# A change to a kernel

A Trainium2 kernel in Tile. Each change is traced through the code before it is run; then its result is given, and at the end why.

## The inputs

From the reference program:

~~~python
D_MODEL = 1024
BATCH = 1
SEQ = 1024
DEPTH = 2
N_MIXERS = 2
N_MLA_LAYERS = (DEPTH + 1) // 2
N_DIFF_LAYERS = DEPTH // 2
MLA_NOPE = 128
MLA_ROPE = 64
MLA_V = 128
MLA_HEADS = D_MODEL // MLA_V
MLA_Q_LORA = 384
MLA_KV_LORA = 256
MLA_ROPE_THETA = 10000.0
DIFF_HEAD_DIM = 64
DIFF_HEADS = D_MODEL // (2 * DIFF_HEAD_DIM)
DIFF_ROT_DIM = DIFF_HEAD_DIM // 4
ROPE_THETA = 500000.0
D_FF = 4 * D_MODEL
Q_BLOCK = 128
DEEPNORM_ALPHA = (2 * DEPTH) ** 0.25
DEEPNORM_BETA = (8 * DEPTH) ** -0.25
LN_EPS = 1e-5
RMS_EPS = 1e-6
kernel_name = "hybrid_mla_diffattn_deepnorm"
_drawn_inputs = setup_inputs
def setup_inputs(seed: int = 0) -> dict:
    key = jax.random.key(seed)
    ks = jax.random.split(key, 24)
    f32 = jnp.float32
    nrm = lambda k, shape, scale: jax.random.normal(k, shape, f32) * scale
    na, nd, L = N_MLA_LAYERS, N_DIFF_LAYERS, DEPTH
    x = jax.random.normal(ks[0], (BATCH, SEQ, D_MODEL), f32)
    offsets = jax.random.randint(ks[1], (BATCH, 1), 0, 4096, dtype=jnp.int32)
    positions = (jnp.arange(SEQ, dtype=jnp.int32)[None, :] + offsets).astype(jnp.int32)
    return {
        "x": x,
        "positions": positions,
        "ln_mix_g": 1.0 + nrm(ks[2], (L, D_MODEL), 0.02),
        "ln_mix_b": nrm(ks[3], (L, D_MODEL), 0.02),
        "mla_w_dq": nrm(ks[4], (na, D_MODEL, MLA_Q_LORA), D_MODEL ** -0.5),
        "mla_q_norm": 1.0 + nrm(ks[5], (na, MLA_Q_LORA), 0.02),
        "mla_w_uq": nrm(ks[6], (na, MLA_Q_LORA, MLA_HEADS * (MLA_NOPE + MLA_ROPE)), MLA_Q_LORA ** -0.5),
        "mla_w_dkv": nrm(ks[7], (na, D_MODEL, MLA_KV_LORA + MLA_ROPE), D_MODEL ** -0.5),
        "mla_kv_norm": 1.0 + nrm(ks[8], (na, MLA_KV_LORA), 0.02),
        "mla_w_ukv": nrm(ks[9], (na, MLA_KV_LORA, MLA_HEADS * (MLA_NOPE + MLA_V)), MLA_KV_LORA ** -0.5),
        "mla_w_o": nrm(ks[10], (na, MLA_HEADS * MLA_V, D_MODEL), DEEPNORM_BETA * (MLA_HEADS * MLA_V) ** -0.5),
        "diff_w_qkv": nrm(ks[11], (nd, D_MODEL, 3 * DIFF_HEADS * 2 * DIFF_HEAD_DIM), D_MODEL ** -0.5),
        "diff_lambda_q1": nrm(ks[12], (nd, DIFF_HEAD_DIM), 0.1),
        "diff_lambda_k1": nrm(ks[13], (nd, DIFF_HEAD_DIM), 0.1),
        "diff_lambda_q2": nrm(ks[14], (nd, DIFF_HEAD_DIM), 0.1),
        "diff_lambda_k2": nrm(ks[15], (nd, DIFF_HEAD_DIM), 0.1),
        "diff_subln": 1.0 + nrm(ks[16], (nd, 2 * DIFF_HEAD_DIM), 0.02),
        "diff_w_o": nrm(ks[17], (nd, DIFF_HEADS * 2 * DIFF_HEAD_DIM, D_MODEL), DEEPNORM_BETA * D_MODEL ** -0.5),
        "ln_ffn_g": 1.0 + nrm(ks[18], (L, D_MODEL), 0.02),
        "ln_ffn_b": nrm(ks[19], (L, D_MODEL), 0.02),
        "ffn_w_up": nrm(ks[20], (L, D_MODEL, D_FF), D_MODEL ** -0.5),
        "ffn_w_down": nrm(ks[21], (L, D_FF, D_MODEL), DEEPNORM_BETA * D_FF ** -0.5),
    }
def setup_inputs(seed=0):
    import zlib
    import numpy as np
    out = dict(_drawn_inputs(seed))
    spreads = {}
    factors = {'mla_q_norm': 8.0,
     'mla_kv_norm': 8.0,
     'diff_lambda_q1': 3.893,
     'diff_lambda_q2': 8.0,
     'diff_lambda_k2': 3.407,
     'diff_subln': 65.557}
    for name, (base, spread) in spreads.items():
        noise = np.random.default_rng([zlib.crc32(name.encode()), seed]).standard_normal(out[name].shape)
        drawn = base * np.exp(spread * noise) if base else spread * noise
        out[name] = __import__('jax').numpy.asarray(drawn.astype(out[name].dtype))
    for name, factor in factors.items():
        out[name] = (out[name] * factor).astype(out[name].dtype)
    return out
~~~

## The kernel

This version passes the check below. Parts that the changes do not touch are left out, as marked.

~~~python
import math
from contextlib import ExitStack
import numpy as np
import concourse.bass as bass
import concourse.tile as tile
from concourse import mybir
from concourse.masks import make_identity
from concourse._compat import with_exitstack
F32 = mybir.dt.float32
F32R = mybir.dt.float32r
BF16 = mybir.dt.bfloat16
F16 = mybir.dt.float16
I32 = mybir.dt.int32
AF = mybir.ActivationFunctionType
ALU = mybir.AluOpType
AX = mybir.AxisListType
DRAM = bass.MemoryType.DRAM
PSUM = bass.MemoryType.PSUM
P = 128
S = 1024
D = 1024
NT = S // P
KT = D // P
H = 8
DFF = 4096
NF = DFF // P
QL = 384
KVL = 256
RP = 64
MLA_SCALE = (128 + 64) ** -0.5
DIFF_SCALE = 64 ** -0.5
ALPHA = 4 ** 0.25
LAMBDA_INIT = 0.8 - 0.6 * math.exp(-0.3)
LN_EPS = 1e-5
RMS_EPS = 1e-6
NEG = -1e30
MAGIC = 12582912.0
P_SCALE = 2.0 ** 15
MLA_LEAD = 0.35
MLA_LAG = 1
DIFF_LEAD = 0.5
DIFF_LAG = 1
TWO_PI_PARTS = []
_rest = 2 * math.pi
for _ in range(3):
    _e = math.floor(math.log2(_rest)) - 7
    _c = math.floor(_rest / 2.0 ** _e) * 2.0 ** _e
    TWO_PI_PARTS.append(_c)
    _rest -= _c
TWO_PI_PARTS.append(float(np.float32(_rest)))
PI_IN = 3.1415925
def inv_freq_table():
    cols = []
    for d, theta in ((64, 10000.0), (16, 500000.0)):
        e = -(np.arange(0, d, 2, dtype=np.float32) / np.float32(d))
        cols.append((np.float64(theta) ** e.astype(np.float64)).astype(np.float32))
    return np.concatenate(cols)[None, :]
@with_exitstack
def trunk(ctx: ExitStack, tc: tile.TileContext, a: dict, inv_freq: bass.AP, out: bass.AP):
    nc = tc.nc
    ctx.enter_context(nc.allow_non_contiguous_dma(reason="weight column blocks"))
    def pool(name, bufs=1, **kw):
        return tc.tile_pool(name=name, bufs=bufs, **kw)
    def phase_pool(stack, name, bufs=1, side="left"):
        return stack.enter_context(pool(name, bufs, side=side, reuse_waits="tile"))
    cp = ctx.enter_context(pool("const"))
    xtp = ctx.enter_context(pool("xt", 8))
    wp = ctx.enter_context(pool("w"))
    sm = ctx.enter_context(pool("small", 4))
    dram = ctx.enter_context(pool("dram", 1, space=DRAM))
    ps = ctx.enter_context(pool("ps", 2, space=PSUM))
    def ps_wide(name):
        return ps.tile([P, 1024], F32, tag="s", name=name)
    def ps_tp(name):
        return ps.tile([P, 512], F32, tag="tp", name=name)
    def ps_mm(name):
        return ps.tile([P, 512], F32, tag="mm", name=name)
    def f(t):
        return t.bitcast(F32)
    ident = cp.tile([P, P], F32, name="ident")
    make_identity(nc, ident)
    ident_r = cp.tile([P, P], F32R, name="ident_r")
    nc.vector.tensor_copy(out=ident_r, in_=ident)
    ident_b = cp.tile([P, P], BF16, name="ident_b")
    nc.vector.tensor_copy(out=ident_b, in_=ident)
    mask_b = cp.tile([P, P], BF16, name="mask_b")
    nc.gpsimd.memset(mask_b, 0.0)
    nc.gpsimd.affine_select(
        out=mask_b, in_=mask_b, pattern=[[-1, P]], compare_op=ALU.is_ge, fill=NEG, base=0, channel_multiplier=1
    )
    def consts(name, values):
        t = cp.tile([P, len(values)], F32, name=name)
        for n, v in enumerate(values):
            nc.vector.memset(t[:, n : n + 1], v)
        return t
    eps_t = consts("eps_t", [LN_EPS, RMS_EPS])
    def bcast(src, n, name, p_, tag):
        t = p_.tile([P, n], F32, name=name, tag=tag)
        nc.gpsimd.dma_start(out=t, in_=src.to_broadcast([P, n]))
        return t
    def split(hi, lo, src, scale=None):
        nc.scalar.copy(out=hi, in_=src)
        nc.vector.tensor_tensor(out=lo, in0=src, in1=f(hi), op=ALU.subtract)
    def rstd_of(ssq, inv_n, eps, name):
        y = sm.tile([P, 1], F32, tag="rs_y", name=f"y_{name}")
        r = sm.tile([P, 1], F32, tag="rs_r", name=f"r_{name}")
        t = sm.tile([P, 1], F32, tag="rs_t", name=f"t_{name}")
        nc.vector.tensor_scalar(out=y, in0=ssq, scalar1=inv_n, scalar2=eps, op0=ALU.mult, op1=ALU.add)
        nc.scalar.activation(t, y, AF.Ln)
        nc.scalar.activation(r, t, AF.Exp, scale=-0.5)
        nc.vector.scalar_tensor_tensor(out=t, in0=r, scalar=y, in1=r, op0=ALU.mult, op1=ALU.mult)
        nc.vector.tensor_scalar(out=t, in0=t, scalar1=-0.5, scalar2=1.5, op0=ALU.mult, op1=ALU.add)
        nc.vector.tensor_tensor(out=r, in0=r, in1=t, op=ALU.mult)
        return r
    def load_split(src, dims, name, hi=None, lo=None, p_=None, tag="ws", bufs=6):
        raw = wp.tile([P] + dims, F32, tag="raw", name=f"{name}_raw", bufs=3)
        if isinstance(src, list):
            for n, part in enumerate(src):
                nc.sync.dma_start(out=raw[:, n], in_=part)
        else:
            nc.sync.dma_start(out=raw, in_=src)
        if hi is None:
            hi = p_.tile([P] + dims, F32R, tag=tag, name=f"{name}_hi", bufs=bufs)
            lo = p_.tile([P] + dims, F32R, tag=tag, name=f"{name}_lo", bufs=bufs)
        split(hi, lo, raw)
        return hi, lo
    def mm3(dst, terms, first=True, last=True):
        n = len(terms)
        for m, (l, r) in enumerate(terms):
            nc.tensor.matmul(dst, l, r, start=first and m == 0, stop=last and m == n - 1)
    def p3(lh, ll, rh, rl):
        return [(lh, rh), (lh, rl), (ll, rh)]
    def new_xt(c, nm):
        return [
            [xtp.tile([P, 4, 512], F32R, tag="xt", name=f"xt_{nm}{c}{hf}{w}") for w in "hl"] for hf in range(2)
        ]
    def transpose_in(src, xt_c, ii, nm):
        for hf in range(2):
            pt = ps_tp(f"tp_{nm}{hf}").rearrange("p (k q) -> p k q", k=4)
            for k in range(4):
                kk = hf * 4 + k
                nc.tensor.transpose(out=pt[:, k, :], in_=src[:, kk * P : (kk + 1) * P], identity=ident)
            hi, lo = xt_c[hf]
            split(hi[:, :, ii * P : (ii + 1) * P], lo[:, :, ii * P : (ii + 1) * P], pt)
    def xs(xt, kk, i0, n):
        c = i0 // 512
        hi, lo = xt[c][kk // 4]
        o = i0 % 512
        return hi[:, kk % 4, o : o + n], lo[:, kk % 4, o : o + n]
    def residual(xrow, y, scale, nm):
        n = sm.tile([P, 1], F32, tag="rsum", name=f"rsum_{nm}")
        nc.vector.scalar_tensor_tensor(
            out=xrow, in0=xrow, scalar=scale, in1=y, op0=ALU.mult, op1=ALU.add, accum_out=n
        )
        nc.vector.tensor_scalar(out=n, in0=n, scalar1=-1.0 / D, scalar2=None, op0=ALU.mult)
        return n
    def ln_stats(xrow, nmean, junk, nm):
        ssq = sm.tile([P, 1], F32, tag="lnsq", name=f"lnsq_{nm}")
        nc.scalar.activation(junk, xrow, AF.Square, bias=nmean, accum_out=ssq)
        return rstd_of(ssq, 1.0 / D, LN_EPS, f"ln_{nm}")
    def ln_apply(dst, xrow, nmean, r, g, b, done=None):
        w = D // 2 if done else D
        for c0 in range(0, D, w):
            c = slice(c0, c0 + w)
            nc.vector.scalar_tensor_tensor(
                out=dst[:, c], in0=xrow[:, c], scalar=nmean, in1=g[:, c], op0=ALU.add, op1=ALU.mult
            )
            nc.vector.scalar_tensor_tensor(
                out=dst[:, c], in0=dst[:, c], scalar=r, in1=b[:, c], op0=ALU.mult, op1=ALU.add
            )
            if done:
                done(c)
    def out_proj(layer, w_o, x_src, nm, stack):
        wo, st = {}, {}
        order = [3, 4, 5, 6, 7, 0, 1, 2]
        def weights(k):
            src = w_o[k * P : (k + 1) * P, :]
            if 3 <= k < 7:
                t = xtp.tile([P, 2, D], F32R, tag="xt", name=f"wo{nm}{k}")
                wo[k] = load_split(src, [D], f"wo{nm}{k}", hi=t[:, 0, :], lo=t[:, 1, :])
            else:
                if not st:
                    st["op"] = phase_pool(stack, f"op{nm}", side="right")
                wo[k] = load_split(src, [D], f"wo{nm}{k}", p_=st["op"], tag="wo", bufs=8)
        def tile_steps(i, x_t, p_=None, bufs=4):
            t = {}
            def start():
                ot = wp.tile([P, H, P], F32, tag="raw", name=f"ot{nm}{i}", bufs=3)
                nc.sync.dma_start(out=ot, in_=ot_d[layer, :, :, i * P : (i + 1) * P].rearrange("h p q -> p h q"))
                t["x"] = x_t()
                nc.sync.dma_start(out=t["x"], in_=x_src[i * P : (i + 1) * P, :])
                for hf in range(2):
                    hl = [
                        (p_ or st["op"]).tile([P, 4, P], F32R, tag="ot", name=f"ot{w}{nm}{i}{hf}", bufs=bufs)
                        for w in "hl"
                    ]
                    split(*hl, ot[:, hf * 4 : hf * 4 + 4, :])
                    t[hf] = hl
            def products(k):
                if k == order[0]:
                    t["y"] = ps_wide(f"o{nm}{i}")
                lh, ll = (w[:, k % 4, :] for w in t[k // 4])
                for nh in range(2):
                    ns = slice(nh * 512, (nh + 1) * 512)
                    mm3(t["y"][:, ns], p3(lh, ll, wo[k][0][:, ns], wo[k][1][:, ns]), first=k == order[0], last=k == order[-1])
            def end():
                nmean = residual(t["x"], t["y"], ALPHA, f"m{nm}{i}")
                st[i] = t["x"], nmean, ln_stats(t["x"], nmean, t["y"], f"m{nm}{i}")
            return [(0.1, start)] + [(1.3, lambda k=k: products(k)) for k in order] + [(0.1, end)]
        return weights, tile_steps, st
    ot_d = dram.tile([2, H, P, S], F32, name="ot_d")
    x1_d = dram.tile([S, D], F32, name="x1_d")
    NFR = 40
    trig_s = cp.tile([P, NT, NFR], F32, name="trig_s")
    trig_c = cp.tile([P, NT, NFR], F32, name="trig_c")
    pos_i = cp.tile([P, NT], I32, name="pos_i")
    nc.gpsimd.dma_start(out=pos_i, in_=a["positions"].rearrange("o (i p) -> p (o i)", p=P))
    pos_f = cp.tile([P, NT], F32, name="pos_f")
    frq = bcast(inv_freq, NFR, "frq", cp, "frq")
    def make_trig():
        tmp = wp.tile([P, 3, NT, NFR], F32, tag="raw", name="trig_tmp", bufs=3)
        ang, n, r = tmp[:, 0], tmp[:, 1], tmp[:, 2]
        nc.vector.tensor_copy(out=pos_f, in_=pos_i)
        nc.vector.tensor_tensor(
            out=ang,
            in0=pos_f.unsqueeze(2).to_broadcast([P, NT, NFR]),
            in1=frq.unsqueeze(1).to_broadcast([P, NT, NFR]),
            op=ALU.mult,
        )
        for shift, dst in ((0.0, trig_s), (0.25, trig_c)):
            nc.vector.tensor_scalar(
                out=n, in0=ang, scalar1=1.0 / (2 * math.pi), scalar2=shift, op0=ALU.mult, op1=ALU.add
            )
            nc.vector.tensor_scalar(out=n, in0=n, scalar1=MAGIC, scalar2=None, op0=ALU.add)
            nc.vector.tensor_scalar(out=n, in0=n, scalar1=-MAGIC, scalar2=None, op0=ALU.add)
            src = ang
            for c in TWO_PI_PARTS:
                nc.vector.scalar_tensor_tensor(out=r, in0=n, scalar=-c, in1=src, op0=ALU.mult, op1=ALU.add)
                src = r
            if shift:
                nc.vector.tensor_scalar(out=r, in0=r, scalar1=math.pi / 2, scalar2=None, op0=ALU.add)
            nc.vector.tensor_scalar(out=r, in0=r, scalar1=PI_IN, scalar2=-PI_IN, op0=ALU.min, op1=ALU.max)
            sin_ins = nc.scalar.activation(dst, r, AF.Sin)
        with tc.issue_after(sin_ins.ins):
            nc.scalar.preload_act_table_set("natural_log_exp_and_others")
    def softmax_exp(sps, nk, p_, nm, bufs):
        nmx = sm.tile([P, 1], F32, tag="nmx", name=f"nmx_{nm}")
        nc.vector.tensor_reduce(out=nmx, in_=sps[:, :nk], axis=AX.X, op=ALU.max, negate=True)
        pe = p_.tile([P, 1024], F32, tag="p", name=f"p_{nm}", bufs=bufs) if p_ else sps
        sume = sm.tile([P, 1], F32, tag="sume", name=f"sume_{nm}")
        nc.scalar.activation(pe[:, :nk], sps[:, :nk], AF.Exp, bias=nmx, accum_out=sume)
        rec = sm.tile([P, 1], F32, tag="rec", name=f"rec_{nm}")
        nc.vector.reciprocal(rec, sume)
        return pe, sume, rec
    def scores(sps, i, pairs):
        nk = (i + 1) * P
        for c0 in range(0, nk, 512):
            n = max(256, min(512, nk - c0))
            dst = sps[:, c0 : c0 + n]
            diag = c0 <= i * P < c0 + 512
            for m, (q_, k_) in enumerate(pairs):
                nc.tensor.matmul(dst, q_, k_(c0 // 512, n), start=m == 0, stop=m == len(pairs) - 1)
                if m == 0 and diag:
                    nc.tensor.matmul(sps[:, i * P : (i + 1) * P], ident_b, mask_b, start=False, stop=False)
    def weights_out(pe, scale, i, pts, key, p_, nm, tag, bufs):
        nk = (i + 1) * P
        nj = i + 1 + (i + 1) % 2
        ph = p_.tile([P, 2 * S], F16, tag=tag, name=f"ph{nm}", bufs=bufs)
        if i % 2 == 0:
            pts[key] = p_.tile([P, 2, 2 * nj, P], F16, tag=f"pt16{i}", name=f"pt16{nm}")
            nc.gpsimd.memset(ph[:, : 2 * nj * P].rearrange("q (w n) -> q w n", w=2)[:, :, nk : nk + P], 0.0)
        hi, lo = ph[:, :nk], ph[:, nj * P : nj * P + nk]
        nc.scalar.mul(hi, pe[:, :nk], scale)
        nc.vector.scalar_tensor_tensor(
            out=lo, in0=pe[:, :nk], scalar=scale, in1=hi, op0=ALU.mult, op1=ALU.subtract
        )
        nc.sync.dma_start(
# ... lines 278 to 281 left out
    def pv_steps(u, tile_of, v_of, p_, nm, bufs, finish):
        st = {}
        nj = 2 * u + 2
        def widened(jj):
            if jj == 0:
                st["p"] = tile_of().rearrange("k t (w j) q -> k w j t q", w=2)
            hi = p_.tile([P, 2, 2, P], F32R, tag="pt", name=f"pth_{nm}_{jj}", bufs=bufs)
            lo = p_.tile([P, 2, 2, P], F32R, tag="pt", name=f"ptl_{nm}_{jj}", bufs=bufs)
            nc.scalar.copy(out=hi, in_=st["p"][:, 0, 2 * jj : 2 * jj + 2])
            nc.scalar.copy(out=lo, in_=st["p"][:, 1, 2 * jj : 2 * jj + 2])
            st[jj] = [t.rearrange("k j t q -> k j (t q)") for t in (hi, lo)]
        def product(jj):
            if jj == 0:
                st["av"] = ps_mm(f"av_{nm}")[:, :256]
            hi, lo = st.pop(jj)
            for j2 in range(2):
                j = 2 * jj + j2
                vh, vl = v_of(j)
                mm3(st["av"], p3(vh, vl, hi[:, j2, :], lo[:, j2, :]), first=j == 0, last=j == nj - 1)
            if jj == u:
                finish(st["av"])
        steps = [(0.0, lambda: widened(0))]
        for jj in range(u + 1):
            if jj < u:
                steps.append((0.0, lambda jj=jj: widened(jj + 1)))
            steps.append((1.3, lambda jj=jj: product(jj)))
        return steps
    def merge(main, fill, lead=1.0):
        tm = sum(c for c, _ in main) or 1.0
        tf = sum(c for c, _ in fill) or 1.0
        dm = df = 0.0
        out_, m, n = [], 0, 0
        while m < len(main) or n < len(fill):
            if n < len(fill) and (m == len(main) or df / tf * lead <= dm / tm):
                df += fill[n][0]
                out_.append(fill[n])
                n += 1
            else:
                dm += main[m][0]
                out_.append(main[m])
                m += 1
        return out_
    def attention(score_steps, value_steps, filler, s_lead, lag=0):
        def unit_scores(n):
            h, u = divmod(n, 4)
            return score_steps(h, 2 * u) + score_steps(h, 2 * u + 1) if h < H else []
        for n in range(-1, 4 * H + lag):
            values = value_steps(*divmod(n - lag, 4)) if n >= lag else []
            fill = filler(*divmod(n, 4)) if n < 4 * H else filler(H - 1, n - 4 * H + 4)
            for _, step in merge(merge(values, unit_scores(n + 1), s_lead), fill):
                step()
    op_stack = ExitStack()
    with ExitStack() as ml:
        ws = phase_pool(ml, "mla_ws")
        kp = phase_pool(ml, "mla_k")
        kA = kp.tile([P, S], F32R, name="kA")
        kB = kp.tile([P, S], F32R, name="kB")
        cT_stack = ExitStack()
        mp = phase_pool(cT_stack, "mla", side="right")
        cT = [mp.tile([P, 5, S], F32R, name=f"cT_{w}") for w in "hl"]
        with ExitStack() as mas:
            ma = phase_pool(mas, "mla_a")
            xt = [new_xt(c, "a") for c in range(2)]
            def load_x(i):
                xn = wp.tile([P, D], F32, tag="raw", name=f"xin_{i}", bufs=3)
                nc.sync.dma_start(out=xn, in_=a["x"][0, i * P : (i + 1) * P, :])
                transpose_in(xn, xt[i // 4], i % 4, f"xin{i}")
            load_x(0)
            make_trig()
            wdq, wdkv = [], []
            for nm, wt, wd in (("mla_w_dq", wdq, QL), ("mla_w_dkv", wdkv, KVL + RP)):
                for k in range(0, KT, 2):
                    src = a[nm][0, k * P : (k + 2) * P, :].rearrange("(k p) n -> p k n", p=P)
                    in_ws = nm == "mla_w_dq" and k < 4
                    hl = load_split(
                        src,
                        [2, wd],
                        f"{nm}{k}",
                        p_=ws if in_ws else ma,
                        tag="ws" if in_ws else nm,
                        bufs=4 if nm == "mla_w_dq" else 8,
                    )
                    wt.append(hl)
                load_x(1 if nm == "mla_w_dq" else 2)
            g_bc = ma.tile([P, QL + KVL], F32, name="g_bc")
            nc.gpsimd.dma_start(out=g_bc[:, :QL], in_=a["mla_q_norm"].to_broadcast([P, QL]))
            nc.gpsimd.dma_start(out=g_bc[:, QL:], in_=a["mla_kv_norm"].to_broadcast([P, KVL]))
            nc.vector.tensor_scalar(
                out=g_bc[:, :QL], in0=g_bc[:, :QL], scalar1=MLA_SCALE, scalar2=None, op0=ALU.mult
            )
            def down_proj(i):
                if i + 3 < NT:
                    load_x(i + 3)
                cn = ma.tile([P, 640], F32, tag="cn", name=f"cn_{i}", bufs=2)
                pkv = None
                for nm, wt, wd, o, nn in (("q", wdq, QL, 0, QL), ("kv", wdkv, KVL + RP, QL, KVL)):
                    pd = ps_mm(f"d{nm}_{i}")[:, :wd]
                    for k in range(KT):
                        xh, xl = xs(xt, k, i * P, P)
                        wh, wl = (t[:, k % 2, :] for t in wt[k // 2])
                        mm3(pd, p3(xh, xl, wh, wl), first=k == 0, last=k == KT - 1)
                    ssq = sm.tile([P, 1], F32, tag="ssq", name=f"ssq{nm}_{i}")
# ... lines 384 to 394 left out
                kr = ma.tile([P, RP], F32, tag="kr", name=f"kr_{i}", bufs=2)
                tmp = ma.tile([P, 4, 32], F32, tag="ktmp", name=f"ktmp_{i}", bufs=2)
# ... lines 397 to 404 left out
                z = ma.tile([P, 3, RP], F32R, tag="kz", name=f"kz_{i}", bufs=2)
# ... lines 406 to 409 left out
            def down_transposed(i, cn, z):
                pt = ps_tp(f"kt{i}")
                for k, dst in ((0, kA), (1, kB)):
                    nc.tensor.transpose(
                        out=pt[:, k * P : (k + 1) * P].bitcast(F32R),
                        in_=z[:, k : k + 2, :].rearrange("p a r -> p (a r)"),
                        identity=ident_r,
                    )
                    nc.scalar.copy(out=dst[:, i * P : (i + 1) * P], in_=pt[:, k * P : (k + 1) * P])
                for k0, nb in ((0, 3), (3, 2)):
                    pt = ps_tp(f"ct{i}_{k0}").rearrange("p (k q) -> p k q", k=4)
                    for k in range(nb):
                        nc.tensor.transpose(
                            out=pt[:, k, :], in_=cn[:, (k0 + k) * P : (k0 + k + 1) * P], identity=ident
                        )
                    sl = (slice(None), slice(k0, k0 + nb), slice(i * P, (i + 1) * P))
                    split(cT[0][sl], cT[1][sl], pt[:, :nb, :])
            prev = None
            for i in range(NT):
                cur = down_proj(i)
                if prev:
# ... lines 431 to 436 left out
        P_BUFS, PT_BUFS = 3, 4
# ... lines 438 to 442 left out
        def rope_steps(half):
            st = {}
            def start():
                st["w"] = load_split(
                    [wuq[:, k, 4 * half : 4 * half + 4, 128:192] for k in range(3)], [3, 4, RP], f"wuqr{half}", p_=ws, bufs=4
                )
                for g in (2 * half, 2 * half + 1):
                    qr[g] = xtp.tile([P, 2, S], F32R, tag="xt", name=f"qr_{g}")
            def tile_(i):
                pq = ps_mm(f"qr{half}_{i}")[:, :256]
                tk = slice(i * P, (i + 1) * P)
                for k in range(3):
                    wh, wl = (t[:, k].rearrange("p h r -> p (h r)") for t in st["w"])
                    mm3(pq, p3(cT[0][:, k, tk], cT[1][:, k, tk], wh, wl), first=k == 0, last=k == 2)
                pq = pq.rearrange("p (h r) -> p h r", h=4)
                x1, x2 = pq[:, :, :32], pq[:, :, 32:]
                cs = trig_c[:, i, :32].unsqueeze(1).to_broadcast([P, 4, 32])
                sn = trig_s[:, i, :32].unsqueeze(1).to_broadcast([P, 4, 32])
                tmp = ah.tile([P, 4, 4, 32], F32, tag="pt", name=f"qtmp{half}_{i}", bufs=PT_BUFS)
                nc.vector.tensor_tensor(out=tmp[:, 0], in0=x1, in1=cs, op=ALU.mult)
                nc.vector.tensor_tensor(out=tmp[:, 1], in0=x2, in1=sn, op=ALU.mult)
                nc.vector.tensor_tensor(out=tmp[:, 2], in0=x2, in1=cs, op=ALU.mult)
                nc.vector.tensor_tensor(out=tmp[:, 3], in0=x1, in1=sn, op=ALU.mult)
                nc.gpsimd.tensor_tensor(out=tmp[:, 0], in0=tmp[:, 0], in1=tmp[:, 1], op=ALU.subtract)
                nc.gpsimd.tensor_tensor(out=tmp[:, 2], in0=tmp[:, 2], in1=tmp[:, 3], op=ALU.add)
                z = ah.tile([P, 4, 2, 2, 32], F32R, tag="pt", name=f"qz{half}_{i}", bufs=PT_BUFS)
                for part, src in ((0, tmp[:, 0]), (1, tmp[:, 2])):
                    nc.scalar.copy(out=z[:, :, 0, part, :], in_=src)
                    nc.vector.tensor_tensor(
                        out=z[:, :, 1, part, :], in0=src, in1=f(z[:, :, 0, part, :]), op=ALU.subtract
                    )
                zf = z.rearrange("p h w a r -> p h (w a r)")
                pt = ps_tp(f"qt{half}_{i}").rearrange("p (k q) -> p k q", k=4)
                for k in range(4):
                    nc.tensor.transpose(out=pt[:, k, :].bitcast(F32R), in_=zf[:, k, :], identity=ident_r)
                nc.vector.tensor_copy(out=qr[2 * half][:, :, tk], in_=pt[:, 0:2, :])
                nc.scalar.copy(out=qr[2 * half + 1][:, :, tk], in_=pt[:, 2:4, :])
            return [(0.1, start)] + [(1.0, lambda i=i: tile_(i)) for i in range(NT)]
        def proj_steps(h):
            g, hh = divmod(h, 2)
            def load():
                wq[g] = load_split([wuq[:, k, 2 * g : 2 * g + 2, :128] for k in range(3)], [3, 2, P], f"wuq{g}", p_=ws, bufs=4)
                wk[g] = load_split(wukv[:, :, g * 512 : (g + 1) * 512], [2, 512], f"wukv{g}", p_=ws, tag="wukv", bufs=2)
                for h2 in (2 * g, 2 * g + 1):
                    vv[h2] = xtp.tile([P, 2, NT, P], F32R, tag="xt", name=f"v{h2}")
            def value(i):
# ... lines 489 to 499 left out
                for h2 in range(2):
                    t = vv[2 * g + h2]
                    split(t[:, 0, i : i + 2, :], t[:, 1, i : i + 2, :], pv[:, :, h2, :])
            def alloc():
                qn[h] = xtp.tile([P, 2, S], F32R, tag="xt", name=f"qn{h}")
                kn[h] = {}
            def chunk(c, dst_h, dst_l, w, off, nk, nm):
                ck = slice(c * 512, (c + 1) * 512)
                pq = ps_mm(f"{nm}{h}_{c}")
                for k in range(nk):
                    mm3(
                        pq,
                        p3(w[0](k), w[1](k), cT[0][:, off + k, ck], cT[1][:, off + k, ck]),
                        first=k == 0,
                        last=k == nk - 1,
                    )
                split(dst_h, dst_l, pq)
            def keys(c):
                t_ = ah.tile([P, 2, 512], F32R, tag="kn", name=f"kn{h}_{c}", bufs=3)
                kn[h][c] = t_
                chunk(c, t_[:, 0], t_[:, 1], [lambda k, t=t: t[:, k, hh * 256 : hh * 256 + P] for t in wk[g]], 3, 2, "kn")
            def queries(c):
                ck = slice(c * 512, (c + 1) * 512)
                chunk(c, qn[h][:, 0, ck], qn[h][:, 1, ck], [lambda k, t=t: t[:, k, hh, :] for t in wq[g]], 0, 3, "qn")
            return load, alloc, keys, queries, value
        def mla_score(h, i):
            return [(1.1 * (i // 4 + 1), lambda: mla_score_tile(h, i))]
        def mla_score_tile(h, i):
            g, hh = divmod(h, 2)
            q_ = slice(i * P, (i + 1) * P)
            nk = (i + 1) * P
            sps = ps_tp(f"s{h}_{i}") if i < 4 and h not in (0, 2) else ps_wide(f"s{h}_{i}")
            qh, ql = qn[h][:, 0, q_], qn[h][:, 1, q_]
            kh, kl = (lambda c, n, w=w: kn[h][c][:, w, :n] for w in range(2))
            ka, kb = (lambda c, n, t=t: t[:, c * 512 : c * 512 + n] for t in (kA, kB))
            qrh = qr[g][:, hh, q_]
            scores(sps, i, [(qh, kh), (qh, kl), (ql, kh), (qrh, ka), (qrh, kb)])
            pe, _, rec = softmax_exp(sps, nk, None, f"{h}_{i}", 0)
            nc.vector.tensor_scalar(out=rec, in0=rec, scalar1=P_SCALE, scalar2=None, op0=ALU.mult)
            weights_out(pe, rec, i, pts, (h, i // 2), ah, f"{h}_{i}", "p", P_BUFS)
        def mla_value(h, u):
            def finish(av):
                ob = sm.tile([P, 256], F32, tag="ob", name=f"ob{h}_{u}", bufs=2)
                nc.scalar.mul(ob, av, 1.0 / P_SCALE)
                nc.sync.dma_start(out=ot_d[0, h, :, u * 256 : (u + 1) * 256], in_=ob)
            return pv_steps(
                u,
                lambda: pts.pop((h, u)),
                lambda j: (vv[h][:, 0, j, :], vv[h][:, 1, j, :]),
                ah,
                f"{h}_{u}",
# ... lines 551 to 554 left out
        def mla_filler(h, u):
            if (h, u) in done:
                return []
            done.add((h, u))
            if h == H - 1:
                return last_filler(u)
            if u == 3:
                h += 1
                _, _, keys, queries, value = proj[h]
                steps = [(1.3, lambda: keys(1)), (2.0, lambda: queries(1))]
                return steps + ([(1.3, lambda i=i: value(i)) for i in (0, 2)] if h % 2 == 0 else [])
            if u == 0:
                return [(1.3, lambda i=i: proj[h][4](i)) for i in (4, 6)] if h % 2 == 0 else []
            if u == 1:
                return rope_steps(1) if h == 2 else []
            proj[h + 1] = load, alloc, keys, queries, value = proj_steps(h + 1)
            steps = [(0.1, load)] if h % 2 else []
            return steps + [(0.0, alloc), (1.3, lambda: keys(0)), (2.0, lambda: queries(0))]
        wo_load, o_steps, o_state = out_proj(0, a["mla_w_o"][0], a["x"][0], "A", op_stack)
        early = {}
        def last_filler(u):
            if u < 3:
                steps = [(0.1, cT_stack.close)] if u == 0 else []
                return steps + [(0.1, lambda k=k: wo_load(k)) for k in ((7, 0, 1), (2, 3, 4), (5, 6))[u]]
            def x_t(i):
                if i == 0:
                    early["x"] = xtp.tile([P, 2, D], F32, tag="xt", name="x_early")
                return early["x"][:, i]
            return o_steps(u - 3, lambda: x_t(u - 3)) if u - 3 < 2 else []
        first = mla_filler(-1, 2) + mla_filler(-1, 3) + mla_filler(0, 0)
        for _, step in merge(rope_steps(0), first):
            step()
        attention(mla_score, mla_value, mla_filler, MLA_LEAD, MLA_LAG)
    def mixer_out_and_ffn(layer, o_steps, st, n_early, op_stack, ffn_dst, nm):
        with ExitStack() as fs:
            ws = phase_pool(fs, f"ws{nm}")
            fp = phase_pool(fs, f"ffn{nm}")
            X = [fp.tile([P, D], F32, name=f"X{nm}{i}") for i in range(NT)]
            gb = {}
            xt = [None, None]
            def to_xt(dst, i, w):
                if i % 4 == 0:
                    dst[i // 4] = new_xt(i // 4, f"{w}{nm}")
                transpose_in(X[i], dst[i // 4], i % 4, f"{w}{nm}{i}")
            with ExitStack() as os_:
                for key in ("g", "b"):
                    gb["m" + key] = bcast(a[f"ln_mix_{key}"][layer : layer + 1, :], D, f"lnm{key}{nm}", fp, key)
                op3 = phase_pool(os_, f"ot{nm}")
                for i in range(NT):
                    if i >= n_early:
                        for _, step in o_steps(i, lambda i=i: X[i], op3, 6):
                            step()
                    xrow, nmean, r = st[i]
                    ln_apply(X[i], xrow, nmean, r, gb["mg"], gb["mb"])
                    if i >= n_early and i > 0:
                        for j in range(0 if i == n_early else i - 1, i):
                            to_xt(xt, j, "f")
                to_xt(xt, NT - 1, "f")
            op_stack.close()
            hp = phase_pool(fs, f"h{nm}", side="right")
            for key in ("g", "b"):
                gb["f" + key] = bcast(a[f"ln_ffn_{key}"][layer : layer + 1, :], D, f"lnf{key}{nm}", fp, key)
            wu = a["ffn_w_up"][layer].rearrange("(k p) n -> p k n", p=P)
            xt_n = [None, None]
            sizes = [2] + [3] * 10 if layer == 0 else [2, 2] + [3] * 8 + [4]
            groups = [list(range(sum(sizes[:n]), sum(sizes[: n + 1]))) for n in range(len(sizes))]
            for fg in groups:
                last = fg[-1] == NF - 1
                hs, wd = [], []
                for n, fb in enumerate(fg):
                    uh, ul = load_split(wu[:, :, fb * P : (fb + 1) * P], [KT, P], f"wu{nm}{fb}", p_=ws)
                    p_, tag = (ws, "ws") if n == 3 else (hp, "wd")
                    wd.append(
                        load_split(a["ffn_w_down"][layer, fb * P : (fb + 1) * P, :], [D], f"wd{nm}{fb}", tag=tag, p_=p_)
                    )
                    ph = ps_wide(f"h{nm}{fb}")
                    for c in range(2):
                        for k in range(KT):
                            xh, xl = xs(xt, k, c * 512, 512)
                            mm3(
                                ph[:, c * 512 : (c + 1) * 512],
# ... lines 636 to 639 left out
                    hr = hp.tile([P, S], F32, tag="hr", name=f"hr{nm}{fb}", bufs=1)
                    nc.scalar.activation(hr, ph, AF.Relu)
                    nc.vector.tensor_tensor(out=hr, in0=hr, in1=hr, op=ALU.mult)
                    p_, tag, nb = (wp, "raw", 3) if n == 3 else (hp, "h", 6)
                    hh = p_.tile([P, S], F32R, tag=tag, name=f"hh{nm}{fb}", bufs=nb)
                    hl = p_.tile([P, S], F32R, tag=tag, name=f"hl{nm}{fb}", bufs=nb)
                    split(hh, hl, hr)
                    hs.append((hh, hl))
                for i in range(NT):
                    tk = slice(i * P, (i + 1) * P)
                    if last:
                        wide = ps_wide(f"y{nm}{fg[0]}{i}")
                        py = [wide[:, :512], wide[:, 512:]]
                    else:
                        py = [ps_tp(f"y{nm}{fg[0]}{i}0"), ps_mm(f"y{nm}{fg[0]}{i}1")]
                    for nh in range(2):
# ... lines 656 to 665 left out
                        if fg[0] == 0:
                            nc.vector.scalar_tensor_tensor(
                                out=X[i][:, ns], in0=X[i][:, ns], scalar=ALPHA, in1=py[nh], op0=ALU.mult, op1=ALU.add
                            )
                        else:
                            nc.vector.tensor_tensor(out=X[i][:, ns], in0=X[i][:, ns], in1=py[nh], op=ALU.add)
                    if not last:
                        continue
                    def store(c=slice(0, D), i=i, tk=tk):
                        nc.sync.dma_start(out=ffn_dst[tk, c], in_=X[i][:, c])
                    nmean = residual(X[i], wide, 1.0, f"f{nm}{i}")
                    end = layer == 1 and i == NT - 1
                    r = ln_stats(X[i], nmean, wide, f"f{nm}{i}")
                    ln_apply(X[i], X[i], nmean, r, gb["fg"], gb["fb"], store if end else None)
                    if not end:
                        store()
                    if layer == 0 and i > 0:
                        to_xt(xt_n, i - 1, "n")
            if layer == 0:
                to_xt(xt_n, NT - 1, "n")
            return xt_n
    xt1 = mixer_out_and_ffn(0, o_steps, o_state, 2, op_stack, x1_d, "A")
    op_stack = ExitStack()
    wo_load, o_steps, o_state = out_proj(1, a["diff_w_o"][0], x1_d, "B", op_stack)
    with ExitStack() as df:
        pp = phase_pool(df, "diff_p")
        dp_stack = ExitStack()
        dp = phase_pool(dp_stack, "diff", side="right")
        D_P_BUFS, D_PT_BUFS = 2, 6
        ones_r = pp.tile([P, P], F32R, name="ones_r")
        nc.vector.memset(f(ones_r), 1.0)
        lamv = wp.tile([P, 4, 64], F32, tag="raw", name="lamv", bufs=3)
        for n, key in enumerate(("q1", "k1", "q2", "k2")):
            nc.gpsimd.dma_start(out=lamv[:, n, :], in_=a[f"diff_lambda_{key}"].to_broadcast([P, 64]))
        ldot = cp.tile([P, 2], F32, name="ldot")
# ... lines 701 to 706 left out
        nlam = cp.tile([P, 1], F32, name="nlam")
        nc.vector.tensor_tensor(out=nlam, in0=ldot[:, 1:2], in1=ldot[:, 0:1], op=ALU.subtract)
        nc.vector.tensor_scalar(out=nlam, in0=nlam, scalar1=-LAMBDA_INIT, scalar2=None, op0=ALU.add)
        span = cp.tile([P, 1], F32, name="span")
        nc.vector.tensor_scalar(out=span, in0=nlam, scalar1=-1.0, scalar2=None, op0=ALU.mult)
        nc.vector.tensor_tensor(out=span, in0=span, in1=nlam, op=ALU.max)
        nc.vector.tensor_scalar(
            out=span, in0=span, scalar1=1.0 / P_SCALE, scalar2=1.0 / P_SCALE, op0=ALU.mult, op1=ALU.add
        )
        unit = cp.tile([P, 1], F32, name="unit")
        nc.vector.reciprocal(unit, span)
        gsub = cp.tile([P, 1], F32, name="gsub")
# ... lines 719 to 722 left out
        def qkv_load(h):
            w3[h] = []
            for k in range(0, KT, 2):
                hl = load_split(
                    [wqkv[:, k + kk, :, h, :] for kk in range(2)], [2, 3, P], f"wqkv{h}{k}", p_=dp, bufs=8
                )
                w3[h].append([t.rearrange("p k t n -> p k (t n)") for t in hl])
        def qkv_alloc(h):
            if h == 0:
                q_tile(0, 0)
                work_tiles(0, 0)
            dv[h] = pp.tile([P, 2, NT, P], F32R, tag="v", name=f"dv{h}", bufs=2)
        def q_tile(h, i):
            qT[h, i] = dp.tile([P, 4, P], F32R, tag="qT", name=f"qT{h}_{i}", bufs=8)
        def work_tiles(h, i):
            dz[h, i] = (
                dp.tile([P, 4, 3, 64], F32R, tag="dz", name=f"dz{h}_{i}", bufs=2),
                dp.tile([P, 4, 64], F32, tag="qk", name=f"qk{h}_{i}", bufs=1),
                dp.tile([P, 4, 4, 8], F32, tag="rtmp", name=f"rtmp{h}_{i}", bufs=1),
            )
        def qkv_part(h, i, k0):
            if k0 == 0:
                qkv_ps[h, i] = ps_mm(f"qkv{h}_{i}")[:, :384]
            pq = qkv_ps[h, i]
            for k in (k0, k0 + 1):
                xh, xl = xs(xt1, k, i * P, P)
                wh, wl = (t[:, k % 2, :] for t in w3[h][k // 2])
                mm3(pq, p3(xh, xl, wh, wl), first=k == 0, last=k == KT - 1)
            if k0 + 2 == KT:
                qkv_out(h, i, qkv_ps.pop((h, i)))
# ... lines 753 to 771 left out
        def qk_transposed(h, i):
# ... lines 773 to 791 left out
            if i % 4 == 0:
                kT[h, i // 4] = pp.tile([P, 2, 512], F32R, tag="kT", name=f"kT{h}_{i}", bufs=3)
            nc.vector.tensor_copy(out=kT[h, i // 4][:, :, i % 4 * P : (i % 4 + 1) * P], in_=pt[:, 0:2, :])
        def qkv_steps(h, i):
            steps = []
            if i == 0:
                steps.append((0.0, lambda: (qkv_load(h), qkv_alloc(h))))
            for k0 in range(0, KT, 2):
                steps.append((1.0, lambda k0=k0: qkv_part(h, i, k0)))
                if k0 == 4 and i > 0:
                    steps.append((0.1, lambda: qk_transposed(h, i - 1)))
            if i == NT - 1:
                steps.append((0.1, lambda: qk_transposed(h, i)))
            return steps
        def diff_score(h, i):
            return [(0.5 * (i // 4 + 1), lambda m=m: diff_score_map(h, i, m)) for m in range(2)]
        def diff_score_map(h, i, m):
            nk = (i + 1) * P
            if m == 0:
                pe1[h, i] = qT.pop((h, i))
                q = pe1[h, i]
            else:
                q = pe1[h, i][0]
            sps = ps_wide(f"ds{h}_{i}_{m}")
            scores(sps, i, [(q[:, 2 * m + w, :], lambda c, n: kT[h, c][:, m, :n]) for w in range(2)])
            nj = i + 1 + (i + 1) % 2
            if m == 0:
                pe1[h, i] = q, *softmax_exp(sps, nk, pp, f"d{h}_{i}_0", D_P_BUFS)
                return
            _, p1, s1, r1 = pe1.pop((h, i))
            p2, _, r2 = softmax_exp(sps, nk, None, f"d{h}_{i}_1", 0)
            nc.vector.tensor_scalar(out=r2, in0=r2, scalar1=s1, scalar2=nlam, op0=ALU.mult, op1=ALU.mult)
            nc.vector.scalar_tensor_tensor(
                out=p1[:, :nk], in0=p2[:, :nk], scalar=r2, in1=p1[:, :nk], op0=ALU.mult, op1=ALU.add
            )
            nc.vector.tensor_tensor(out=r1, in0=r1, in1=unit, op=ALU.mult)
            weights_out(p1, r1, i, dpts, (h, i // 2), pp, f"d{h}_{i}", "ph", 2)
        def diff_value(h, u):
            st = {}
            def finish(av):
                ob = sm.tile([P, 256], F32, tag="ob", name=f"dob{h}_{u}", bufs=2)
                nc.scalar.mul(ob, av, span)
                sq = pp.tile([P, 256], F32, tag="pt", name=f"sq{h}_{u}", bufs=D_PT_BUFS)
                nc.vector.tensor_tensor(out=sq, in0=ob, in1=ob, op=ALU.mult)
                sqs = pp.tile([P, 2, 256], F32R, tag="pt", name=f"sqs{h}_{u}", bufs=D_PT_BUFS)
                split(sqs[:, 0, :], sqs[:, 1, :], sq)
                st["o"] = ob, sq, sqs
            def normed():
                ob, sq, sqs = st["o"]
                pm = ps_mm(f"ms{h}_{u}")[:, :256]
                for w in range(2):
                    nc.tensor.matmul(pm, ones_r, sqs[:, w, :], start=w == 0, stop=w == 1)
                nc.scalar.activation(sq, pm, AF.Ln, scale=1.0 / P, bias=eps_t[:, 1:2])
                nc.scalar.activation(sq, sq, AF.Exp, scale=-0.5)
                nc.vector.scalar_tensor_tensor(out=ob, in0=ob, scalar=gsub, in1=sq, op0=ALU.mult, op1=ALU.mult)
                nc.sync.dma_start(out=ot_d[1, h, :, u * 256 : (u + 1) * 256], in_=ob)
            steps = pv_steps(
                u,
                lambda: dpts.pop((h, u)),
                lambda j: (dv[h][:, 0, j, :], dv[h][:, 1, j, :]),
                pp,
                f"d{h}_{u}",
                D_PT_BUFS,
                finish,
            )
            late = norm_late.pop() if norm_late else None
            norm_late.append((0.5, normed))
            return steps[:2] + ([late] if late else []) + steps[2:]
        def diff_filler(h, u):
            if h == H - 1 and u >= 2:
                return last_filler(u)
            tiles = ([(h, 6)], [(h, 7), (h + 1, 0)], [(h + 1, 1), (h + 1, 2), (h + 1, 3)], [(h + 1, 4), (h + 1, 5)])[u]
            steps = [s for t in tiles if t[0] < H for s in qkv_steps(*t)]
            return steps
        early = {}
        def last_filler(u):
            if u == 2:
                return [(0.1, lambda k=k: wo_load(k)) for k in range(3, 7)]
            def x_t(i):
                if i == 0:
                    early["x"] = xtp.tile([P, 2, D], F32, tag="xt", name="x_earlyB")
                return early["x"][:, i]
            steps = [(0.1, dp_stack.close)] + [(0.1, lambda k=k: wo_load(k)) for k in (7, 0, 1, 2)] if u == 3 else []
            return steps + o_steps(u - 3, lambda: x_t(u - 3))
        for t in range(4):
            for _, step in qkv_steps(0, t):
                step()
        norm_late = []
        attention(diff_score, diff_value, diff_filler, DIFF_LEAD, DIFF_LAG)
        norm_late.pop()[1]()
    mixer_out_and_ffn(1, o_steps, o_state, 2, op_stack, out[0], "B")
_INS = [
    "x", "positions", "ln_mix_g", "ln_mix_b", "mla_w_dq", "mla_q_norm", "mla_w_uq", "mla_w_dkv", "mla_kv_norm",
    "mla_w_ukv", "mla_w_o", "diff_w_qkv", "diff_lambda_q1", "diff_lambda_k1", "diff_lambda_q2", "diff_lambda_k2",
    "diff_subln", "diff_w_o", "ln_ffn_g", "ln_ffn_b", "ffn_w_up", "ffn_w_down",
]
def kernel(**inputs):
    import concourse.bacc as bacc
    from concourse.bass_utils import run_bass_kernel_spmd
    nc = bacc.Bacc("TRN2", target_bir_lowering=False, num_devices=1)
    arrays, aps = {}, {}
    host = {name: np.ascontiguousarray(inputs[name]) for name in _INS}
    host["inv_freq"] = inv_freq_table()
    for name, arr in host.items():
        arrays[f"in_{name}_dram"] = arr
        aps[name] = nc.dram_tensor(
            f"in_{name}_dram", arr.shape, mybir.dt.from_np(arr.dtype), kind="ExternalInput"
        ).ap()
    out = nc.dram_tensor("out_0_dram", (1, S, D), F32, kind="ExternalOutput").ap()
# ... lines 901 to 906 left out
~~~

## The check

Each version is built for the chip and then run in the instruction-level simulator with its race detector on. The run must end, and the outputs must be finite and agree with the reference within bounds. A version can fail by a data race, a semaphore race, a deadlock, NaN or inf, wrong values, a read of memory that it has not written, or a refusal by the build. The simulator fills memory that was never written with NaN and refuses most reads of bytes that still belong to an earlier tile. Tile gives a tile its slot at its first write; tiles of one tag take their slots in the order in which the code first writes them, while other ready work may be reordered; a deadlock over slots is found when the kernel is built.

## Change 1, to the kernel above

~~~diff
--- before.py
+++ after.py
@@ -38,6 +38,8 @@
 P_SCALE = 2.0 ** 15
 MLA_LEAD = 0.35
 MLA_LAG = 1
+LAST_UNITS = [1, 2, 3, 0]
+OUT_TILES = [2, 3, 0, 1, 4, 5, 6, 7]
 DIFF_LEAD = 0.5
 DIFF_LAG = 1
 TWO_PI_PARTS = []
@@ -98,7 +100,7 @@
         t = p_.tile([P, n], F32, name=name, tag=tag)
         nc.gpsimd.dma_start(out=t, in_=src.to_broadcast([P, n]))
         return t
-    def split(hi, lo, src, scale=None):
+    def split(hi, lo, src):
         nc.scalar.copy(out=hi, in_=src)
         nc.vector.tensor_tensor(out=lo, in0=src, in1=f(hi), op=ALU.subtract)
     def rstd_of(ssq, inv_n, eps, name):
@@ -322,11 +324,14 @@
                 m += 1
         return out_
     def attention(score_steps, value_steps, filler, s_lead, lag=0):
+        def unit(n):
+            h, u = divmod(n, 4)
+            return h, LAST_UNITS[u] if h == H - 1 else u
         def unit_scores(n):
-            h, u = divmod(n, 4)
+            h, u = unit(n)
             return score_steps(h, 2 * u) + score_steps(h, 2 * u + 1) if h < H else []
         for n in range(-1, 4 * H + lag):
-            values = value_steps(*divmod(n - lag, 4)) if n >= lag else []
+            values = value_steps(*unit(n - lag)) if n >= lag else []
             fill = filler(*divmod(n, 4)) if n < 4 * H else filler(H - 1, n - 4 * H + 4)
             for _, step in merge(merge(values, unit_scores(n + 1), s_lead), fill):
                 step()
@@ -580,7 +585,7 @@
                 if i == 0:
                     early["x"] = xtp.tile([P, 2, D], F32, tag="xt", name="x_early")
                 return early["x"][:, i]
-            return o_steps(u - 3, lambda: x_t(u - 3)) if u - 3 < 2 else []
+            return o_steps(OUT_TILES[u - 3], lambda: x_t(u - 3)) if u - 3 < 2 else []
         first = mla_filler(-1, 2) + mla_filler(-1, 3) + mla_filler(0, 0)
         for _, step in merge(rope_steps(0), first):
             step()
@@ -593,23 +598,23 @@
             gb = {}
             xt = [None, None]
             def to_xt(dst, i, w):
-                if i % 4 == 0:
+                if dst[i // 4] is None:
                     dst[i // 4] = new_xt(i // 4, f"{w}{nm}")
                 transpose_in(X[i], dst[i // 4], i % 4, f"{w}{nm}{i}")
             with ExitStack() as os_:
                 for key in ("g", "b"):
                     gb["m" + key] = bcast(a[f"ln_mix_{key}"][layer : layer + 1, :], D, f"lnm{key}{nm}", fp, key)
                 op3 = phase_pool(os_, f"ot{nm}")
-                for i in range(NT):
-                    if i >= n_early:
+                for n, i in enumerate(OUT_TILES):
+                    if n >= n_early:
                         for _, step in o_steps(i, lambda i=i: X[i], op3, 6):
                             step()
                     xrow, nmean, r = st[i]
                     ln_apply(X[i], xrow, nmean, r, gb["mg"], gb["mb"])
-                    if i >= n_early and i > 0:
-                        for j in range(0 if i == n_early else i - 1, i):
+                    if n >= n_early:
+                        for j in OUT_TILES[0 if n == n_early else n - 1 : n]:
                             to_xt(xt, j, "f")
-                to_xt(xt, NT - 1, "f")
+                to_xt(xt, OUT_TILES[-1], "f")
             op_stack.close()
             hp = phase_pool(fs, f"h{nm}", side="right")
             for key in ("g", "b"):
@@ -860,6 +865,8 @@
         def diff_filler(h, u):
             if h == H - 1 and u >= 2:
                 return last_filler(u)
+            if h == H - 1:
+                return [s for t in ((6, 7), ())[u] for s in qkv_steps(h, t)]
             tiles = ([(h, 6)], [(h, 7), (h + 1, 0)], [(h + 1, 1), (h + 1, 2), (h + 1, 3)], [(h + 1, 4), (h + 1, 5)])[u]
             steps = [s for t in tiles if t[0] < H for s in qkv_steps(*t)]
             return steps
@@ -872,7 +879,7 @@
                     early["x"] = xtp.tile([P, 2, D], F32, tag="xt", name="x_earlyB")
                 return early["x"][:, i]
             steps = [(0.1, dp_stack.close)] + [(0.1, lambda k=k: wo_load(k)) for k in (7, 0, 1, 2)] if u == 3 else []
-            return steps + o_steps(u - 3, lambda: x_t(u - 3))
+            return steps + (o_steps(OUT_TILES[u - 3], lambda: x_t(u - 3)) if u < 5 else [])
         for t in range(4):
             for _, step in qkv_steps(0, t):
                 step()
~~~

### Trace

1. The hunks in order.
- Constants: `LAST_UNITS = [1, 2, 3, 0]` and `OUT_TILES = [2, 3, 0, 1, 4, 5, 6, 7]` are added.
- `split` loses `scale`, which its body never used.
- `attention`: `unit(n)` permutes the units of head 7, for scores and values. The filler keeps its plain numbering. Touched: tags `pt16{i}`, `qT`, `kT`, `kn`, `tp`, `s`, `mm`.
- MLA `last_filler`: the early output tiles become 2 and 3, in the halves of `x_early`.
- `mixer_out_and_ffn`: tiles are visited in `OUT_TILES` order, and `to_xt` allocates when its entry is None. Touched: tag `xt`, `X`, `st`.
- `diff_filler`: head 7 makes tiles 6 and 7 in u=0 and nothing in u=1.
- Diff `last_filler`: tiles from `OUT_TILES`, none from u=5 on.

2. `split`. Every printed call passes three arguments. Some of the callers' lines are left out, so those calls are not judged.

3. The trips of `attention` with H=8 and lag=1: n runs from -1 to 32. Scores of index m are issued in trip m-1, values of index m in trip m+1. Indices 28, 29, 30, 31 are now units 1, 2, 3, 0 of head 7. `unit(32)` gives h=8, which skips the permutation, and `if h < H else []` returns no scores. The last values are index 31, in trip 32. Each unit occurs once.

4. MLA: do keys and queries exist when head 7 begins with tiles 2 and 3? Trip 27 issues them. `nk` is 384, then 512, so only `kn[7][0]` and query columns 256 to 511 are read. `keys(0)` and `queries(0)` ran in trip 26, in `mla_filler(6, 2)`. Unit 2 goes in trip 28 and needs chunk 1, which `mla_filler(6, 3)` makes in trip 27. Values of heads 6 and 7 come from `value(0)` and `value(2)` in trip 23, `value(4)` and `value(6)` in trip 24. `cT_stack.close` in trip 28 follows the last projection. The new order meets every write.

5. Tag `pt16{i}` has one slot per unit in its pool. Does the shorter distance make a write precede the release it needs? Unit 1: 25 to 28, old values in trip 26, new write in trip 27. Unit 2: 26 to 29, trips 27 and 28. Unit 3: 27 to 30, trips 28 and 29. Unit 0: 24 to 31. Each old reader is issued a whole trip earlier, so distance 3 suffices.

6. Diff, trip 27: scores of (7,2) and (7,3) while the filler makes (7,4) and (7,5). The dangerous place is `qk_transposed(7, 3)`, issued only inside `qkv_steps(7, 4)` after `k0 == 4`; it fills key columns 384 to 511 of `kT[7, 0]`. Is it issued before `diff_score_map(7, 3, 0)`? The merges have to be run.
Values are (6,2): W0, W1, late norm 0.5, P0 1.3, W2, P1 1.3, P2 1.3; total 4.4. Scores are four steps of 0.5, lead 0.5. S20 first (0.125); W0, W1 and the norm reach 0.114, not enough; P0 reaches 0.409; then S21, S30, S31 follow. The main list is S20, W0, W1, norm, P0, S21, S30, S31, W2, P1, P2, total 6.4.
Fill totals 8.2: Q0, Q2, Q4, T3 (0.1), Q6, and the same for tile 5. Q0 gives 0.122. S20 gives 0.078; the norm gives 0.156, so Q2 (0.244). P0 gives 0.359, so Q4 (0.366). S21 gives 0.4375, so T3 (0.378) and Q6 (0.500). Then S30.
T3 is traced one step before S30, so Tile sees the write first. S20 and S21 read columns 0 to 383, already made through T2 in trip 26.

7. Trip 28: unit 2 needs T4 and T5. T4 ran in trip 27 within `qkv_steps(7, 5)`. T5 sits in `qkv_steps(7, 6)` of trip 28.
Values (6,3) total 5.7, scores four steps of 1.0. Main: S40, W0, W1, norm, P0, S41, S50, W2, P1, S51, W3, P2, P3, total 9.7. Fill total is 4.1 + 4.2 = 8.3.
Q0 0.120; S40 0.103; norm 0.155, so Q2 0.241; P0 0.289, so Q4 0.361; S41 0.392, so T5 0.373, then Q6 0.494; then S50. T5 precedes S50. Had the filler kept only tile 6 here, T7 would have come in trip 29 beside unit 3; moving tile 7 forward puts T6 and T7 in trip 28, ahead of unit 3 in trip 29.

8. Slots of `qT`: `bufs=8`. Tiles (7,0) and (7,1) are now held until trip 30. Head 7 has exactly eight, and head 6's last are read in trip 26, so even all eight together fit. `kT` with three: `kT[7, 1]` at T4 in trip 27 needs the slot of `kT[6, 0]`, last read in trip 26. `dp_stack.close` in trip 31 comes after the scores of unit 0 in trip 30. The inner lines of `qk_transposed` and `qkv_out` are left out.

9. PSUM tag `mm`, two slots, trip 28: tile 6's accumulator, the norm's `pm` before P0, then `av`. Tile 7's accumulator follows Q6 of tile 6, so no third accumulation stays open. Trip 29 has no filler. Tag `s`: trips 31 and 32 have no scores, leaving it to the early output tiles. No cycle appears.

10. Tag `pt` for unit 0 after unit 3, six slots: `steps[:2]` is W0 and P0, so P0's finish takes two more beside the held `sq` and `sqs`: 2 + 2 + 2 = 6. The norm then frees the old pair. Unit 1 after head 6's unit 3 has W0 and W1, four, plus two. Both fit; `ob` needs its two slots.

11. Early tiles: is `ot_d` written for columns 256 to 511 of head 7? MLA values of unit 1 run in trip 29, and tiles 2 and 3 load in trips 31 and 32. In diff, unit 1's `normed` is issued with the next values, trip 30. Tiles 0 and 1 load in the mixer, after trip 32 and after `norm_late.pop()[1]()`. The DRAM tile is tracked by Tile, which makes the loads wait. `x_t(0)` allocates and `x_t(1)` uses the other half; `x_src` rows use the real tile number.

12. Mixer: positions 0 and 1 read `st[2]` and `st[3]`. Position 2 (tile 0) transposes tiles 2 and 3, position 3 tile 0, position 4 tile 1, position 5 tile 4, then 5, 6, and 7 at the end. `xt[0]` is made at tile 2 under `if dst[i // 4] is None`, `xt[1]` at tile 4. All eight column blocks are written. The pressure on `xt` slots is at the same positions as before: four weights plus four tiles of `xt[0]`, with `x_early` done. `xt[1]`'s writes wait for tile 7's products, which need `s` and `ot`, not `xt`, so they can go ahead. In the FFN loop `to_xt(xt_n, ...)` runs in order from 0.

13. Weighing: no fault was found. The riskiest new access is `diff_score_map(7, 3, 0)` reading key tile 3 (with its twin for tile 5), closed by the merge putting `qk_transposed(h, i - 1)` immediately ahead of it. What remains open is the left-out lines. The forecast is a pass.

Verdict before the run: it passes the check (chance of passing: 87 in 100).

### Result

The version read memory that it had not written, or went out of bounds.

~~~text
RuntimeError: Attempt to read data for sbuf tensor kT7_4_16066 (id: 2269) accessed memory that's potentially conflicting with
  - kT6_0_14847 (line 798, id: 2068)
~~~

## Trying a fix

The read is of `kT7_4` (id 2269). The conflicting owner is `kT6_0` (id 2068), whose line 798 is the `kT` allocation; with `bufs=3` the fourth tile after it inherits its slot. In `scores`, i=4 gives nk=640, so at c0=512 n = max(256, 128) = 256. S40 therefore reads key tiles 4 and 5, not only 4. Step 7 checks T5 only against S50: its own order has S40 after Q0, and T5 much later. `LAST_UNITS` moved unit 2's scores from trip 29 to trip 28, so columns 128 to 255 are read unwritten. T5 must precede trip 28. Issuing it right after tile 5's last product does that, keeping units and tile loads; narrowing n would change every head. Tile 0 has the same widening, but its partner is long written; MLA keys come in whole chunks.

~~~diff
--- before.py
+++ after.py
@@ -804,7 +804,7 @@
             for k0 in range(0, KT, 2):
                 steps.append((1.0, lambda k0=k0: qkv_part(h, i, k0)))
-                if k0 == 4 and i > 0:
+                if k0 == 4 and i > 0 and (h, i) != (H - 1, 6):
                     steps.append((0.1, lambda: qk_transposed(h, i - 1)))
-            if i == NT - 1:
+            if i == NT - 1 or (h, i) == (H - 1, 5):
                 steps.append((0.1, lambda: qk_transposed(h, i)))
             return steps
~~~

T5 now ends trip 27's filler, before both maps of S40, and still lies between the output of tile 5 and that of tile 6. Trip 27's fill becomes 8.3: Q4 ends at 0.361, above P0's 0.359, S21 reaches 0.4375, and T3 still precedes S30. Trip 28's fill becomes 8.2 and holds T6 and T7, ahead of unit 3. No tile is added. The left-out lines of `qk_transposed` and a hidden second fault remain the risk. Chance of passing: 89 in 100.

The patched version passed the check.

The pass confirms that issuing `qk_transposed(7, 5)` in trip 27 removes the refused read; the patched version was not run on a chip. The patch cures the fault for the check. Three details of the try are off. "The fourth tile after it": it is the third. "Both maps of S40": S40 is map 0 of tile 4 and S41 is map 1; both have the widened read, and both came before T5 in the failed version. "T5 must precede trip 28": preceding S40 is enough, so the start of trip 28 would also serve. With the patch, the products Q0, Q2 and Q4 of tile 6 no longer lie between Q6 of tile 5 and T5; they are still issued, after T5.

## Why change 1 failed

The line that decides is `n = max(256, min(512, nk - c0))`: a score tile reads at least 256 key columns in its last chunk. The checker's stated rule refuses most reads of bytes that still belong to an earlier tile, and this matmul's read is among them, whether or not the scores are kept. Before the change, T5 in trip 28 came a trip ahead of these scores.

By the code a chip should not be harmed (not run): the stale keys produce only score columns 640 to 767, while softmax and the weights use `[:, :nk]`. The Trainium skill's page "TensorE: Matmul & The Clock Gate" states that a matmul computes `lhsT.T @ rhs`, so a moving column affects only its own output column.

On a chip. Only the checker objects to this; by the code and the pages no harm to the result on a chip follows (not run).

The trace in hindsight. Step 7 said "unit 2 needs T4 and T5" but closed with "T5 precedes S50", assuming that tile 4's score needs only keys up to tile 4. Its merge totals 9.7 and 8.3 recount correctly.

Step 6 used the true width for tile 2: nk=384 exceeds 256, so columns 0 to 383 are right. Applying the same line to nk-c0=128 would have shown the read of tile 5. Step 4's MLA reads survive this width, because `keys(c)` writes whole 512-column chunks.

Step 13's "no fault was found" is false, and so is its choice of the riskiest access. It looked at the diagonal score of tile 5 and not at the widened read by tile 4. Its "immediately ahead" and step 6's "one step before S30" are also inexact, because Q6 lies between T3 and S30 and between T5 and S50; this does not affect the result. The slot count in step 8 was sound, yet a free slot did not show that all its columns had been written. The patched version keeps both new orders, so neither had to be given up.

To carry over. When attention units are reordered against the steps that fill their keys, compute the padded read width of each score tile, here 256 columns for i=4, and, to pass this check, require every column's write to be issued first, even where the extra scores are discarded.
